# A change to a kernel

A Trainium2 kernel in Tile. Each change is traced through the code before it is run; then its result is given, and at the end why.

## The inputs

From the reference program:

~~~python
D_MODEL = 1024
BATCH = 1
SEQ = 512
DEPTH = 2
DEC_BATCH = 1
DEC_SEQ = 256
PAST_LEN = 128
GRID_W = 64
HEAD_DIM = 64
D_FF = 2752
NORM_EPS = 1e-6
ROPE_THETA = 10000.0
Q_BLOCK = 128
NA_HEADS = 8
NA_WIN_ROWS = 8
NA_WIN_COLS = 16
MLA_HEADS = 8
MLA_Q_RANK = 384
MLA_KV_RANK = 256
MLA_NOPE_DIM = 64
MLA_ROPE_DIM = 32
MLA_V_DIM = 64
GQA_HEADS = 16
GQA_KV_HEADS = 4
N_EVEN = (DEPTH + 1) // 2
N_ODD = DEPTH // 2
NA_WIDTH = NA_HEADS * HEAD_DIM
AB_IN_WIDTH = 3 * NA_WIDTH + MLA_Q_RANK + MLA_KV_RANK + MLA_ROPE_DIM
AB_OUT_WIDTH = NA_WIDTH + MLA_HEADS * MLA_V_DIM
C_OUT_WIDTH = GQA_HEADS * HEAD_DIM
C_IN_WIDTH = C_OUT_WIDTH + 2 * GQA_KV_HEADS * HEAD_DIM
kernel_name = "hybrid_grid_encoder_na_mla_gqa"
_drawn_inputs = setup_inputs
def setup_inputs(seed: int = 0) -> dict:
    key = jax.random.key(seed)
    ks = jax.random.split(key, 24)
    def dense(k, shape, fan_in):
        return jax.random.normal(k, shape, jnp.float32) * (fan_in ** -0.5)
    def gain(k, shape):
        return 1.0 + 0.02 * jax.random.normal(k, shape, jnp.float32)
    return {
        "x_prompt": jax.random.normal(ks[0], (BATCH, SEQ, D_MODEL), jnp.float32),
        "x_sample": jax.random.normal(ks[1], (DEC_BATCH, DEC_SEQ, D_MODEL), jnp.float32),
        "norm_ffn1": gain(ks[2], (DEPTH, D_MODEL)),
        "ffn1_wg": dense(ks[3], (DEPTH, D_MODEL, D_FF), D_MODEL),
        "ffn1_wu": dense(ks[4], (DEPTH, D_MODEL, D_FF), D_MODEL),
        "ffn1_wd": dense(ks[5], (DEPTH, D_FF, D_MODEL), D_FF),
        "norm_mix": gain(ks[6], (DEPTH, D_MODEL)),
        "ab_w_in": dense(ks[7], (N_EVEN, D_MODEL, AB_IN_WIDTH), D_MODEL),
        "ab_na_bias": 0.02 * jax.random.normal(ks[8], (N_EVEN, NA_HEADS, 2 * NA_WIN_ROWS - 1, 2 * NA_WIN_COLS - 1), jnp.float32),
        "ab_q_norm": gain(ks[9], (N_EVEN, MLA_Q_RANK)),
        "ab_w_uq": dense(ks[10], (N_EVEN, MLA_Q_RANK, MLA_HEADS * (MLA_NOPE_DIM + MLA_ROPE_DIM)), MLA_Q_RANK),
        "ab_kv_norm": gain(ks[11], (N_EVEN, MLA_KV_RANK)),
        "ab_w_ukv": dense(ks[12], (N_EVEN, MLA_KV_RANK, MLA_HEADS * (MLA_NOPE_DIM + MLA_V_DIM)), MLA_KV_RANK),
        "ab_w_out": dense(ks[13], (N_EVEN, AB_OUT_WIDTH, D_MODEL), AB_OUT_WIDTH),
        "c_w_in": dense(ks[14], (N_ODD, D_MODEL, C_IN_WIDTH), D_MODEL),
        "c_q_norm": gain(ks[15], (N_ODD, HEAD_DIM)),
        "c_k_norm": gain(ks[16], (N_ODD, HEAD_DIM)),
        "c_w_out": dense(ks[17], (N_ODD, C_OUT_WIDTH, D_MODEL), C_OUT_WIDTH),
        "norm_ffn2": gain(ks[18], (DEPTH, D_MODEL)),
        "ffn2_wg": dense(ks[19], (DEPTH, D_MODEL, D_FF), D_MODEL),
        "ffn2_wu": dense(ks[20], (DEPTH, D_MODEL, D_FF), D_MODEL),
        "ffn2_wd": dense(ks[21], (DEPTH, D_FF, D_MODEL), D_FF),
        "final_norm": gain(ks[22], (D_MODEL,)),
    }
def setup_inputs(seed=0):
    import zlib
    import numpy as np
    out = dict(_drawn_inputs(seed))
    spreads = {}
    factors = {'norm_ffn1': 4.479,
     'norm_mix': 8.0,
     'ab_na_bias': 8.0,
     'ab_q_norm': 8.0,
     'ab_kv_norm': 8.0,
     'c_q_norm': 8.0,
     'c_k_norm': 8.0,
     'norm_ffn2': 5.111,
     'final_norm': 2.825}
    for name, (base, spread) in spreads.items():
        noise = np.random.default_rng([zlib.crc32(name.encode()), seed]).standard_normal(out[name].shape)
        drawn = base * np.exp(spread * noise) if base else spread * noise
        out[name] = __import__('jax').numpy.asarray(drawn.astype(out[name].dtype))
    for name, factor in factors.items():
        out[name] = (out[name] * factor).astype(out[name].dtype)
    return out
~~~

## The kernel

This version passes the check below. Parts that the changes do not touch are left out, as marked.

~~~python
from collections import deque
from contextlib import ExitStack
import numpy as np
import concourse.bass as bass
import concourse.tile as tile
from concourse import mybir
from concourse.masks import make_identity
F32 = mybir.dt.float32
F32R = mybir.dt.float32r
AF = mybir.ActivationFunctionType
ALU = mybir.AluOpType
AX = mybir.AxisListType
E = mybir.EngineType
NOSYNC = mybir.DependencyInfo(mybir.DependencyClass.NoSync, mybir.DependencyReason.DATA)
P = 128
D = 1024
KT = D // P
DFF = 2752
NP_, NS = 512, 256
T = NP_ + NS
# ... lines 21 to 23 left out
HD = 64
NAH, MH, GH, GKV = 8, 8, 16, 4
QR, KVR, ROPE = 384, 256, 32
MD = HD + ROPE
BP, BS = 63, 127
TH = T // 2
HALVES = (slice(0, TH), slice(TH, T))
NEG = -1e30
def f32(ap):
    return ap.bitcast(F32)
# ... lines 34 to 47 left out
        self.k, self.pool, self.tag, self.bufs = k, pool, tag, bufs
        self.todo, self.raw, self.ready = deque(), deque(), deque()
# ... lines 50 to 52 left out
    def entry(self, load, prepare):
        self.todo.append((load, prepare))
    def fetch(self, n):
        while len(self.raw) < n and len(self.raw) < len(self.todo):
            self.raw.append(self.todo[len(self.raw)][0]())
# ... lines 58 to 61 left out
    def get(self, ahead=0):
        self.prefetch(1 + ahead)
        return self.ready.popleft()
# ... lines 65 to 88 left out
class Kernel:
    def __init__(self, tc, ctx, I):
        self.tc, self.nc, self.ctx, self.I = tc, tc.nc, ctx, I
        nc = self.nc
        self.const = ctx.enter_context(tc.tile_pool(name="const", bufs=1))
        self.dram = ctx.enter_context(tc.tile_pool(name="dram", bufs=1, space=bass.MemoryType.DRAM))
# ... lines 95 to 107 left out
        self.wp = ctx.enter_context(tc.tile_pool(name="w", bufs=3))
        self.gu = Weights(self, self.wp, "gu", 4)
# ... lines 110 to 112 left out
    def pool(self, name, bufs=1, side="left", **kw):
        return self.tc.tile_pool(name=name, bufs=bufs, side=side, reuse_waits="tile", **kw)
    def psum_pool(self, name, bufs=1):
        return self.tc.tile_pool(name=name, bufs=bufs, space=bass.MemoryType.PSUM, reuse_waits="tile")
    def other(self):
        return "left" if self.side == "right" else "right"
    def load_weight(self, parts, rows, n):
        raw = self.wp.tile([P, 1024], F32, tag="raw", name="raw")
        for view, src in parts(raw):
            self.nc.sync.dma_start(out=view, in_=src)
        return raw
    def split_weight(self, pool, tag, bufs, raw, rows, n):
        nc = self.nc
        hi = pool.tile([P, 1024], F32R, tag=tag + "h", name=tag + "h", bufs=bufs)
        lo = pool.tile([P, 1024], F32R, tag=tag + "l", name=tag + "l", bufs=bufs)
# ... lines 128 to 132 left out
        nc.scalar.copy(out=h, in_=r)
# ... lines 134 to 142 left out
    def open_next(self, kind, first=False):
        self.hpool = ExitStack()
        p = self.hpool.enter_context(self.pool("hp", side=self.side))
        if kind == "f":
            self.comb = {n: [p.tile([P, KT // 2, TH], F32R, name=f"{n}{q}") for q in "hl"] for n in ("b11", "b21")}
# ... lines 148 to 151 left out
    def open_x(self, first=False):
# ... lines 153 to 156 left out
        self.ss = p.tile([P, T], F32, name="ss")
# ... lines 158 to 160 left out
    def load_x(self, src, psum, stage, gain):
        nc = self.nc
        raws, g = [], None
# ... lines 164 to 171 left out
        for i, raw in enumerate(raws):
            c = slice(i * P, (i + 1) * P)
            for half in range(2):
                ps = psum.tile([P, 512], F32, tag="ps", name="ps")
# ... lines 176 to 186 left out
                self.norm_half(0, psum.tile([P, 512], F32, tag="ps", name="ps"), g)
# ... lines 188 to 193 left out
    def raw_stats(self, stage, raw, i):
        if i == 0:
            self.ms = self.const.tile([P, TT], F32, tag="ms", name="ms", bufs=2)
        sq = stage.tile([P, D], F32, name="xsq")
        self.nc.scalar.activation(out=sq, in_=raw, func=AF.Square, accum_out=self.ms[:, i:i + 1])
    def rstd(self, ms, a=0, b=TT, src=None):
        nc = self.nc
        nc.vector.tensor_scalar(out=ms[:, a:b], in0=ms[:, a:b] if src is None else src, scalar1=1.0 / D, scalar2=EPS, op0=ALU.mult, op1=ALU.add)
        nc.gpsimd.tensor_tensor(out=self.rc[:, a:b], in0=ms[:, a:b], in1=self.expo[:, a:b], op=ALU.pow)
    def spread(self, j, gain, q):
        nc = self.nc
        x, h, l = (t[:, j, HALVES[q]] for t in (self.x, self.h, self.l))
        nc.scalar.activation(out=h, in_=x, func=AF.Copy, scale=gain[:, j:j + 1])
        nc.vector.scalar_tensor_tensor(out=l, in0=x, scalar=gain[:, j:j + 1], in1=f32(h), op0=ALU.mult, op1=ALU.subtract)
        self.square(j, q)
    def square(self, j, q):
        nc = self.nc
        c = HALVES[q]
        if j == 0:
            nc.scalar.activation(out=self.ss[:, c], in_=self.x[:, j, c], func=AF.Square)
# ... lines 214 to 221 stand in the diff
        nc = self.nc
        rr = self.rstd_rows(q, ps)
        x = self.xn[q]
        for j in range(KT):
            nc.vector.scalar_tensor_tensor(out=x[:, j], in0=self.x[:, j, HALVES[q]], scalar=gain[:, j:j + 1], in1=rr,
                                           op0=ALU.mult, op1=ALU.mult)
            if j % 2:
                n, m = f"b{j // 4 + 1}{q + 1}", j % 4
                hi, lo = (t[:, m - 1:m + 1] for t in self.comb[n])
                nc.scalar.copy(out=hi, in_=x[:, j - 1:j + 1])
                nc.vector.tensor_tensor(out=lo, in0=x[:, j - 1:j + 1], in1=f32(hi), op=ALU.subtract)
    def combine(self, n, out, a, b):
        nc = self.nc
        nc.vector.tensor_tensor(out=out, in0=a, in1=b, op=ALU.subtract)
        hi, lo = self.comb[n]
        nc.scalar.copy(out=hi, in_=out)
        nc.vector.tensor_tensor(out=lo, in0=out, in1=f32(hi), op=ALU.subtract)
    def rstd_cols(self, ps, tiles=range(TT), exact=True):
# ... lines 240 to 242 left out
            sh = self.xp.tile([P, T], F32R, tag="sq", name="ssh", bufs=2)
            sl = self.xp.tile([P, T], F32R, tag="sq", name="ssl", bufs=2)
# ... lines 245 to 255 left out
    def rstd_rows(self, q, ps):
# ... lines 257 to 262 left out
        nc.vector.tensor_tensor(out=rl, in0=rc, in1=f32(rh), op=ALU.subtract)
        ident = self.ident.rearrange("p (o c) -> p o c", o=1).broadcast_to([P, n, P])
        for m, r in enumerate((rh, rl)):
            d = self.xp.tile([P, n, P], F32R, tag="sq", name="diag", bufs=2)
            nc.vector.tensor_tensor(out=d, in0=ident, in1=f32(r).rearrange("p (t o) -> p t o", o=1).broadcast_to([P, n, P]), op=ALU.mult)
            nc.tensor.matmul(ps[:, :TH], self.onesr, d.rearrange("p t c -> p (t c)"), start=m == 0, stop=m == 1)
        return ps[:, :TH]
    def gains(self, name, row):
        g = self.const.tile([P, KT], F32, name=f"g_{name}_{row}")
        with self.nc.allow_non_contiguous_dma(reason="a small vector onto partitions"):
            self.nc.sync.dma_start(out=g, in_=self.I[name][row].rearrange("(j p) -> p j", p=P))
        return g
    NS = 20
# ... lines 276 to 281 stand in the diff
        cols = lambda w, t: w.rearrange("(k p) f -> p k f", p=P)[:, :, t * P:(t + 1) * P]
        def both(raw, ws=(wg, wu)):
            r = raw.rearrange("p (k s c) -> p k s c", k=KT, s=2)
            return [(r[:, :, s, :], w.rearrange("(k p) f -> p k f", p=P)[:, :, nf * P:]) for s, w in enumerate(ws)]
        whole = lambda src: lambda raw: [(raw.rearrange("p (k c) -> p k c", k=KT), src)]
        for w in (wg, wu):
            self.gu.plan(whole(cols(w, self.NS)), P, 1024)
        self.gu.plan(both, P, 1024)
        for t in range(self.NS):
            self.plan_up(F, t, [whole(cols(w, t)) for w in (wg, wu)])
        F.tq = [self.dram.tile([7, P, 2, TH], F32, name=f"tq{n}_{q}") for q in range(self.NS // 4)]
        F.rest = [self.dram.tile([P, T], F32, name=f"rest{n}_{q}") for q in range(2)]
        F.wd = wd
        for i in self.DOWN:
            if i == 0:
                self.plan_rest(wd)
                continue
            for q in range(self.NS // 4):
# ... lines 300 to 329 stand in the diff
    def load_block(self, tile, F, q, a, b):
        for m, src in enumerate(self.down_block(F.wd, q, a, b)):
            self.nc.sync.dma_start(out=tile[:, 512 * m:512 * m + 512], in_=src)
        return tile
    def plan_down(self, F, i, q):
        nc = self.nc
        tt = nc.vector.tensor_tensor
        new = lambda: self.wp.tile([P, 1024], F32, tag="raw", name="raw")
        def stash(which, a, b):
            t = F.stash.tile([P, 1024], F32, name=f"{which}{q}")
# ... lines 340 to 356 stand in the diff
            def load():
                if q < 2:
                    stash("A", 1, 1)
# ... lines 360 to 374 stand in the diff
        self.gu.plan(lambda raw: [(raw[:64, :], wd[a + P:, :]), (raw[64:, :], wd[a + P:, :])], P, -64)
    def mm3h(self, out, wh, wl, xh, xl, start, stop, more=False):
        nc = self.nc
        pairs = [(wh, xh), (wh, xl)] + ([(wl, xh)] if wl is not None else [])
        for n, (w, x) in enumerate(pairs):
            mm = nc.tensor.matmul(out, w, x, start=start and n == 0, stop=stop and n == len(pairs) - 1, skip_group_check=more)
        self.last_mm = mm.ins
    def ffn(self, n, gain, kind, done, after, final, jobs):
# ... lines 383 to 388 stand in the diff
            with ExitStack() as cb:
                p = cb.enter_context(self.pool("combb", side=other))
                for m in ("b22", "t1", "t2", "t3"):
                    self.comb[m] = [p.tile([P, KT // 2, TH], F32R, name=f"{m}{q}") for q in "hl"]
                self.comb["b12"] = [p.tile([P, KT // 2, TH], F32R, tag=f"bt{q}", name=f"b12{q}") for q in "hl"]
                psp = cb.enter_context(self.psum_pool("fps", 8))
                self.ffn_up(F, p, psp, gain)
            self.hpool.close()
            if kind == "final":
                self.open_x()
                final = self.open_final(ctx, final)
            else:
                self.open_next(kind)
            self.ffn_down(F, ctx, done, after, final, jobs)
    def ffn_up(self, F, cpool, psp, gain):
        nc = self.nc
        x = self.xn
        psum = lambda: psp.tile([P, 512], F32, tag="ps", name="ps")
        comb = self.comb
        lo, hi = slice(0, KT // 2), slice(KT // 2, KT)
        us = [self.gu.get(2 - i) for i in range(3)]
        with ExitStack() as cx:
            ep = cx.enter_context(self.pool("rest", side=self.side))
            for q in range(2):
                half = lambda name: ep.tile([P, TH], F32, name=name)
                pss = []
                for i, (wh, wl) in enumerate(us):
                    ps = psum()
                    pss.append(ps)
                    for k in range(KT):
                        w = slice(k * P, (k + 1) * P)
                        bh, bl = (t[:, k % 4] for t in comb[f"b{k // 4 + 1}{q + 1}"])
# ... lines 421 to 426 left out
                nc.scalar.activation(out=g, in_=pss[0][:, :TH], func=AF.Silu)
                nc.vector.tensor_tensor(out=act, in0=pss[1][:, :TH], in1=g, op=ALU.mult)
                nc.sync.dma_start(out=F.rest[0][:, HALVES[q]], in_=act)
                g, act, u2 = half("rg2"), half("ract2"), half("ru2")
                nc.scalar.activation(out=g[:64], in_=pss[2][:64, :TH], func=AF.Silu)
                nc.vector.tensor_copy(out=u2[64:], in_=pss[2][64:, :TH])
                nc.scalar.copy(out=u2[:64], in_=u2[64:])
                nc.vector.tensor_tensor(out=act[:64], in0=g[:64], in1=u2[:64], op=ALU.mult)
                nc.sync.dma_start(out=F.rest[1][:64, HALVES[q]], in_=act[:64])
                if q == 0:
                    b = lambda i, j: x[j - 1][:, (lo, hi)[i - 1]]
# ... lines 438 to 440 left out
        comb["t4"] = [cpool.tile([P, KT // 2, TH], F32R, tag=f"bt{q}", name=f"t4{q}") for q in "hl"]
        self.combine("t4", x[0][:, hi], x[0][:, hi], x[1][:, hi])
        self.xpool.close()
# ... lines 444 to 497 stand in the diff
        tu = self.tu
        def load(src, n):
            t = ring.tile([P, T], F32, tag="traw", name="traw", bufs=2)
            if n == T:
                nc.sync.dma_start(out=t.rearrange("p (m c) -> p m c", m=2), in_=src)
            elif n > 0:
                nc.sync.dma_start(out=t[:, :n], in_=src)
            else:
                for a in (0, 64):
                    nc.sync.dma_start(out=t[a:a + 64, :-n], in_=src)
            return t
        def split(t, n):
            th = ring.tile([P, T], F32R, tag="th", name="th", bufs=2)
            tl = ring.tile([P, T], F32R, tag="tl", name="tl", bufs=2)
            nc.scalar.copy(out=th[:, :n], in_=t[:, :n])
            nc.vector.tensor_tensor(out=tl[:, :n], in0=t[:, :n], in1=f32(th[:, :n]), op=ALU.subtract)
            return th, tl
        rests = 0
        for i in self.DOWN + (0,):
            if i == 0:
# ... lines 518 to 520 left out
                tu.entry(lambda c=c: load(F.rest[1][:64, c], -TH), lambda t: split(t, TH))
            else:
                for q in range(self.NS // 4):
                    tu.entry(lambda i=i, q=q: load(F.tq[q][self.TROW[i]], T), lambda t: split(t, T))
    ADDS = {1: [(0, 0)], 4: [(1, 0)], 5: [(1, 1), (0, 1)], 2: [(0, 0)], 6: [(0, 1)], 7: [(1, 1), (1, 0)], 3: [(0, 1)]}
    def ffn_down(self, F, ctx, done, after, final, jobs):
        nc = self.nc
        gu, tu, x = self.gu, self.tu, self.x
        NQ = self.NS // 4
        F.stash = ctx.enter_context(self.pool("stash", side=self.other()))
        F.A, F.C = {}, {}
        misc = ctx.enter_context(self.pool("misc", side=self.other())).tile([P, T], F32, name="misc") if jobs else None
        psp = ctx.enter_context(self.psum_pool("dps", 2))
        new = lambda tag: psp.tile([P, 1024], F32, tag=tag, name=tag)
        for j in range(KT):
            nc.sync.dma_start(out=x[:, j], in_=self.xscr[j])
        def add(ps, js, c, w=TH, per=512):
            n = len(js)
            v = ps.rearrange("p (b c) -> p b c", c=per)[:, :n, :w]
            xs = x[:, js[0]:js[0] + n, c]
# ... lines 541 to 556 stand in the diff
            if q and final is not None:
                for i in range(TT // 2, TT):
                    ps = new("x")
                    c = slice(i * P - TH, i * P - TH + P)
                    for j in range(KT):
                        w, o = slice(j * P, (j + 1) * P), ps[:, j * P:(j + 1) * P]
                        self.mm3h(o, wh[:, w], wl[:, w], ah[:, c], al[:, c], True, False)
                        self.mm3h(o, sh[:, w], None, bh[:, c], bl[:, c], False, True)
                    add(ps, range(KT), slice(i * P, (i + 1) * P), P, P)
                    final(i, new("y"))
                return
            for j0 in range(0, KT, 2):
                ps = new("x")
                for j in (j0, j0 + 1):
                    w, o = slice(j * P, (j + 1) * P), ps[:, (j - j0) * 512:(j - j0) * 512 + TH]
                    self.mm3h(o, wh[:, w], wl[:, w], ah[:, :TH], al[:, :TH], True, False)
                    self.mm3h(o, sh[:, w], None, bh[:, :TH], bl[:, :TH], False, True)
                add(ps, (j0, j0 + 1), HALVES[q])
                if done is not None:
# ... lines 576 to 581 stand in the diff
                continue
            banks = chain if i in (1, 6, 7) else [new("y" if i == 3 else "x") for _ in range(2)]
            for q in product(i, banks, i not in (6, 7)):
                if i == 3:
                    if final is not None and q > 0 and q < 4:
# ... lines 587 to 594 stand in the diff
        p = ctx.enter_context(self.pool("fin", side=self.side))
        gb = p.tile([P, D], F32, name="gb")
        nc.sync.dma_start(out=gb, in_=self.I["final_norm"].rearrange("(o d) -> o d", o=1).broadcast_to([P, D]))
        ms = p.tile([P, TT], F32, name="fms")
        def leave(i, ps):
            for j in range(KT):
                nc.tensor.transpose(ps[:, j * P:(j + 1) * P], self.x[:, j, i * P:(i + 1) * P], self.ident)
            y = p.tile([P, D], F32, tag="y", name="y", bufs=3)
            sq = p.tile([P, D], F32, tag="ysq", name="ysq", bufs=2)
            nc.scalar.activation(out=sq, in_=ps, func=AF.Square, accum_out=ms[:, i:i + 1])
            self.rstd(ms, i, i + 1)
            nc.vector.tensor_tensor(out=y, in0=ps, in1=gb, op=ALU.mult)
            for c in (slice(0, 512), slice(512, 1024)):
# ... lines 608 to 622 left out
    def proj(self, i, us, n, out, k0=0, k1=KT):
        nc = self.nc
        s = slice(i * P, (i + 1) * P)
        for k in range(k0, k1):
            wh, wl = us[k // 4]
# ... lines 628 to 636 left out
        return self.pj.tile([P, 512], F32, tag=self.tq_tag, name="tq", bufs=1)
# ... lines 638 to 664 left out
    def proj_chunks(self, groups, age, first=False):
        for group in groups:
            us = {}
            for pair in range(3):
                for c, (n, post, key) in enumerate(group):
# ... lines 670 to 686 left out
                    if first:
                        first = False
# ... lines 689 to 698 left out
    def attention(self, heads, fill, rate, poll, lead=6, pbufs=9, late=False, start_fill=1400):
        nc = self.nc
        pool = self.ap_
        of = pool.tile([P, T], F32, name="of")
        S = [(i, n) for i, h in enumerate(heads) for n in range(h.ns)]
        TS = [(i, n) for i, h in enumerate(heads) for n in range(h.ns)]
        st, uses, outs = {}, {}, {}
        self.sums = sums = {}
# ... lines 707 to 731 left out
        def s_step():
# ... lines 733 to 746 left out
            src = ps
            if bias is not None:
                for a, b, bt in bias:
                    nc.vector.tensor_tensor(out=pt[:, a:b], in0=ps[:, a:b], in1=bt, op=ALU.add)
                src = pt
# ... lines 752 to 808 left out
        def leave(h, o, moves):
            k, half = divmod(h.slot, 2)
            mine, its = slice(half * HD, half * HD + HD), slice((1 - half) * HD, (1 - half) * HD + HD)
            if not late and k not in sums:
                sums[k] = pool.tile([P, T], F32, tag="osum", name="osum", bufs=2)
# ... lines 814 to 843 left out
    def bias_tables(self, n, misc):
# ... lines 845 to 847 left out
        raw = misc[:rows * NAH, :cells]
        for r in range(rows):
            d = nc.sync.dma_start(out=raw[r * NAH:(r + 1) * NAH],
                                  in_=self.I["ab_na_bias"][0][:, 7 - r:7 - r + rows].rearrange("h a c -> h (a c)"))
            self.after_product(d)
# ... lines 853 to 858 stand in the diff
            nc.scalar.copy(out=tv[:, pad + a:pad + a + m], in_=rv[:, a:a + m])
            d = self.dram.tile([rows, NAH, ln, w * rows], F32, name=f"nbd_{name}{w}")
            nc.sync.dma_start(out=d.rearrange("r h l x -> (r h) l x"),
                              in_=t[:, o:o + w * rows].rearrange("q (o x) -> q o x", o=1).broadcast_to([rows * NAH, ln, w * rows]))
            self.nb.append(d)
    def rope_tables(self, misc):
# ... lines 865 to 867 left out
        tab, out = (self.xp.tile([P, T], F32, tag="sq", name="tab", bufs=2).rearrange("p (t s d) -> p t s d", t=TT, s=2)
                    for _ in range(2))
        g = misc[:, :2 * HD].rearrange("p (m d) -> p m d", m=2)
        gs = misc[:, 2 * HD:6 * HD].rearrange("p (m s d) -> p m s d", m=2, s=2)
# ... lines 872 to 877 stand in the diff
        nc.vector.tensor_copy(out=gs[:, :, 1, H2:], in_=g[:, :, :H2])
        for m, o in enumerate((out, tab)):
            nc.gpsimd.tensor_tensor(out=o, in0=tab, in1=gs[:, m].rearrange("p (o s) d -> p o s d", o=1)
                                    .broadcast_to([P, TT, 2, HD]), op=ALU.mult)
# ... lines 882 to 884 left out
    def load_bias(self, head):
# ... lines 886 to 892 left out
        for out, src in ((b[:, 0], win(p, PR, BP, 16, 31 - 8, 16, 256)),
# ... lines 894 to 913 left out
    def post_qk(self, u):
        nc = self.nc
        def post(pair, v):
# ... lines 917 to 919 left out
            for t in range(2):
                i = 2 * pair + t
                hl = self.npr.tile([P, 4, 4, HD], F32R, tag="hl", name="hl", bufs=2)
# ... lines 923 to 958 left out
    def latent_chunks(self, M):
        nc = self.nc
        for c in range(2):
            us = [self.gu.get() for _ in range(3)]
            for i in range(TT):
# ... lines 964 to 966 left out
                first = c == 0 and i < 2
# ... lines 968 to 1011 left out
    def split_v(self, hi, lo, i, v):
        nc = self.nc
        src = v.rearrange("p (a d) -> p a d", d=HD)
# ... lines 1015 to 1078 left out
            self.rstd_cols(p.tile([P, 512], F32, name="st"))
        self.xpool.close()
    def out_operand(self, fill, order, bufs, bounce=True):
        nc = self.nc
        self.ot = ExitStack()
        S = Obj()
        S.pool, S.done, S.todo, S.split, S.late, S.polls = None, set(), list(order), deque(), deque(), 0
# ... lines 1086 to 1097 left out
        def split(tail=False):
            _, k, t = S.split.popleft()
            eng = nc.vector if tail else nc.gpsimd
            s, r = t[:, 0], t[:, 1]
            eng.tensor_tensor(out=s, in0=s, in1=r, op=ALU.add)
            if S.pool is not None:
                nc.scalar.copy(out=self.o[:, k, 1], in_=s)
                eng.tensor_tensor(out=self.o[:, k, 0], in0=s, in1=f32(self.o[:, k, 1]), op=ALU.subtract)
                return
            nc.scalar.copy(out=r.bitcast(F32R), in_=s)
            eng.tensor_tensor(out=s.bitcast(F32R), in0=s, in1=r, op=ALU.subtract)
            nc.sync.dma_start(out=self.oscr[k], in_=t)
            S.late.append(k)
# ... lines 1111 to 1147 left out
        self.lq, self.clock, self.flip, self.held, self.spare_banks = deque(), 0, 0, 0, False
# ... lines 1149 to 1203 left out
    def open_mla(self, M, ctx, side):
# ... lines 1205 to 1207 left out
        NQ, NKV = QR // P, KVR // P
# ... lines 1209 to 1219 left out
        def prep(i):
            c = self.cat[:, i]
            cn = mp.tile([P, QR + KVR], F32, tag="cn", name="cn", bufs=1)
            s = mp.tile([P, 4], F32, tag="cs", name="cs", bufs=3)
            nc.scalar.activation(out=cn[:, :QR], in_=c[:, :QR], func=AF.Square, accum_out=s[:, 0:1])
            nc.scalar.activation(out=cn[:, QR:], in_=c[:, QR:QR + KVR], func=AF.Square, accum_out=s[:, 1:2])
            nc.vector.tensor_scalar(out=s[:, 0:1], in0=s[:, 0:1], scalar1=1.0 / QR, scalar2=EPS, op0=ALU.mult, op1=ALU.add)
            nc.vector.tensor_scalar(out=s[:, 1:2], in0=s[:, 1:2], scalar1=1.0 / KVR, scalar2=EPS, op0=ALU.mult, op1=ALU.add)
            nc.gpsimd.tensor_tensor(out=s[:, 2:4], in0=s[:, 0:2], in1=self.expo[:, 0:2], op=ALU.pow)
            nc.gpsimd.tensor_scalar(out=s[:, 2:3], in0=s[:, 2:3], scalar1=float(MD ** -0.5), scalar2=1.0, op0=ALU.mult, op1=ALU.mult)
            for m, (a, b) in enumerate(((0, QR), (QR, QR + KVR))):
                nc.vector.scalar_tensor_tensor(out=c[:, a:b], in0=c[:, a:b], scalar=s[:, 2 + m:3 + m], in1=gb[:, a:b],
                                               op0=ALU.mult, op1=ALU.mult)
            x = c[:, QR + KVR:]
            r = mp.tile([P, 2, ROPE], F32, tag="krt", name="krt", bufs=2)
            self.rotate(r[:, 0], r[:, 1], x, rope[:, i, 0], rope[:, i, 1], H2)
            nc.vector.tensor_tensor(out=r[:, 0], in0=r[:, 0], in1=r[:, 1], op=ALU.add)
            nc.vector.tensor_copy(out=kr[:, i, 0], in_=r[:, 0])
            nc.vector.tensor_tensor(out=kr[:, i, 1], in0=r[:, 0], in1=f32(kr[:, i, 0]), op=ALU.subtract)
            def transposes():
                tok = slice(i * P, (i + 1) * P)
                for a, b in ((0, NQ), (NQ, NQ + NKV)):
                    ps = gps.tile([P, 512], F32, tag="gt", name="gc", bufs=2)
                    for m in range(a, b):
                        nc.tensor.transpose(ps[:, (m - a) * P:(m - a + 1) * P], c[:, m * P:(m + 1) * P], self.ident)
                    pv = ps.rearrange("p (m t) -> p m t", t=P)[:, :b - a]
                    nc.scalar.copy(out=cth[:, a:b, tok], in_=pv)
                    nc.vector.tensor_tensor(out=ctl[:, a:b, tok], in0=pv, in1=f32(cth[:, a:b, tok]), op=ALU.subtract)
                    yield 330
            self.later(transposes())
        M.prep = prep
# ... lines 1251 to 1266 left out
        def product(out, us, n, per, base, count, tok):
            for m in range(count):
                wh, wl = us[m // per]
                c = slice((m % per) * n, (m % per + 1) * n)
                for a, w, first, last in ((cth, wh, m == 0, False), (cth, wl, False, False), (ctl, wh, False, m == count - 1)):
                    mm = nc.tensor.matmul(out, a[:, base + m, tok], w[:, c], start=first, stop=last)
                yield 500
            M.end = mm.ins
# ... lines 1275 to 1346 left out
    def mixer_gqa(self):
# ... lines 1348 to 1350 left out
        self.lq, self.clock, self.flip, self.held, self.spare_banks = deque(), 0, 0, 0, True
        H2 = HD // 2
        order = list(range(KT))
        with ExitStack() as ps, ExitStack() as ctx:
            self.pj = ps.enter_context(self.psum_pool("pj"))
            S = Obj()
# ... lines 1357 to 1412 left out
                            hl = gp.tile([P, 4, 4, HD], F32R, tag="hl", name="hlk", bufs=2)
# ... lines 1414 to 1419 left out
                        hl = gp.tile([P, 2, 4, 2, HD], F32R, tag="hl", name="hlq", bufs=2)
# ... lines 1421 to 1469 left out
            def head(h):
                class Head:
                    need = ("q", h // 4)
                    slot, ns = h, 5
                    def load(self):
# ... lines 1475 to 1495 left out
    def out_proj(self, order):
# ... lines 1497 to 1499 left out
        with self.psum_pool("ops", 4) as psp:
            new = lambda: psp.tile([P, 1024], F32, tag="ps", name="ps")
# ... lines 1502 to 1509 left out
            def add(j, q, ps):
                c = HALVES[q]
                nc.vector.tensor_tensor(out=self.x[:, j, c], in0=ps, in1=self.x[:, j, c], op=ALU.add)
                self.done(j, q)
# ... lines 1514 to 1541 left out
def network(tc, I, O, stages):
    with ExitStack() as ctx:
        k = Kernel(tc, ctx, I)
        k.F = {}
# ... lines 1546 to 1565 left out
        def after_for(n):
            def f(step, psum):
                if step == 0:
                    k.rstd_cols(psum(), range(TT // 2), exact=False)
                elif step == 1:
                    k.norm_half(0, psum(), gain[n])
            return f if stages[n][0] == "f" else None
        def view(dram, n, t):
# ... lines 1574 to 1576 left out
        def final(i):
            return view(O["y_prompt"], NP_, i) if i < NP_ // P else view(O["y_sample"], NS, i - NP_ // P)
        def first(i):
            return view(I["x_prompt"], NP_, i) if i < NP_ // P else view(I["x_sample"], NS, i - NP_ // P)
        with k.psum_pool("lps", 4) as psp, k.pool("load", side=k.other()) as stage:
            g = lambda kind, name, l: k.gains("norm_" + name if kind == "f" else "norm_mix", l)
# ... lines 1583 to 1589 stand in the diff
        if any(s[0] == "c" for s in stages):
            jobs += [k.rope_tables]
        k.has_rc = True
        for n, (kind, name, l) in enumerate(stages):
            last = n + 1 == len(stages)
            k.done = None if last else done_for(n + 1)
            k.after = None if last else after_for(n + 1)
            if kind == "f":
                k.ffn(n, gain[n], "final" if last else stages[n + 1][0], k.done, k.after, final if last else None, jobs)
                jobs = []
            elif kind == "ab":
# ... lines 1601 to 1615 left out
    arrays, I, O = {}, {}, {}
# ... lines 1617 to 1620 left out
        I[name] = nc.dram_tensor(f"in_{name}_dram", a.shape, mybir.dt.from_np(a.dtype), kind="ExternalInput").ap()
# ... lines 1622 to 1627 left out
~~~

## The check

Each version is built for the chip and then run in the instruction-level simulator with its race detector on. The run must end, and the outputs must be finite and agree with the reference within bounds. A version can fail by a data race, a semaphore race, a deadlock, NaN or inf, wrong values, a read of memory that it has not written, or a refusal by the build. The simulator fills memory that was never written with NaN and refuses most reads of bytes that still belong to an earlier tile. Tile gives a tile its slot at its first write; tiles of one tag take their slots in the order in which the code first writes them, while other ready work may be reordered; a deadlock over slots is found when the kernel is built.

## Change 1, to the kernel above

~~~diff
--- before.py
+++ after.py
@@ -214,8 +214,7 @@
         else:
             sq = self.xp.tile([P, T], F32, tag="sq", name="sq", bufs=2)
             nc.scalar.activation(out=sq[:, c], in_=self.x[:, j, c], func=AF.Square)
-            eng = nc.vector if j == KT - 1 else nc.gpsimd
-            eng.tensor_tensor(out=self.ss[:, c], in0=self.ss[:, c], in1=sq[:, c], op=ALU.add)
+            nc.vector.tensor_tensor(out=self.ss[:, c], in0=self.ss[:, c], in1=sq[:, c], op=ALU.add)
     def spill(self, j, q):
         self.nc.sync.dma_start(out=self.xscr[j][:, HALVES[q]], in_=self.x[:, j, HALVES[q]])
     def norm_half(self, q, ps, gain):
@@ -276,6 +275,12 @@
     OPS = {1: "b11", 2: "b21", 3: "b22", 4: "t4", 5: "t1", 6: "t2", 7: "t3"}
     def split(self, raw, n=1024):
         return self.split_weight(self.wp, "gu", 4, raw, P, n)
+    def split_high(self, raw, pool=None, tag="gu", bufs=4, n=1024):
+        hi, lo = ((pool or self.wp).tile([P, n], F32R, tag=tag + q, name=tag + q, bufs=bufs) for q in "hl")
+        self.nc.scalar.copy(out=hi, in_=raw)
+        return hi, lo
+    def split_low(self, raw, u):
+        self.nc.vector.tensor_tensor(out=u[1], in0=raw, in1=f32(u[0]), op=ALU.subtract)
     def plan_ffn(self, n, wg, wu, wd):
         nf = DFF // P
         F = self.F[n] = Obj()
@@ -300,30 +305,15 @@
                 self.plan_down(F, i, q)
         self.plan_rest(wd)
     def plan_up(self, F, t, views):
-        nc = self.nc
-        st = []
-        def sums():
-            g, u = st
-            H = 512
-            tt = nc.vector.tensor_tensor
-            tt(out=u[:, H:], in0=u[:, :H], in1=u[:, H:], op=ALU.add)
-            tt(out=u[:, :H], in0=g[:, :H], in1=u[:, :H], op=ALU.subtract)
-            tt(out=g[:, :H], in0=u[:, H:], in1=g[:, :H], op=ALU.subtract)
-            tt(out=g[:, H:], in0=g[:, H:], in1=g[:, :H], op=ALU.subtract)
-            return self.split(g)
         def load():
             g = self.load_weight(views[0], P, 1024)
             if t == 0:
-                st.extend((g, self.load_weight(views[1], P, 1024)))
-                return
+                return g, self.load_weight(views[1], P, 1024)
             u = F.evac.tile([P, 1024], F32, tag="rawu", name="rawu", bufs=2)
             for view, src in views[1](u):
-                nc.sync.dma_start(out=view, in_=src)
-            st.extend((g, u))
-        self.gu.entry(load, lambda _: self.split(st[0]))
-        self.gu.entry(lambda: None, lambda _: self.split(st[1][:, 512:], 512))
-        self.gu.entry(lambda: None, lambda _: sums())
-        self.gu.entry(lambda: None, lambda _: self.split(st[1]))
+                self.nc.sync.dma_start(out=view, in_=src)
+            return g, u
+        self.gu.entry(load, lambda raw: raw)
     DOWN = (1, 4, 5, 2, 6, 7, 0, 3)
     def down_block(self, wd, q, a, b):
         return [wd[(4 * q + 2 * m + b - 1) * P:(4 * q + 2 * m + b) * P, 512 * (a - 1):512 * a] for m in range(2)]
@@ -340,17 +330,20 @@
             getattr(F, which)[q] = self.load_block(t, F, q, a, b)
             return t
         def s1(raw):
-            A, C = F.A[q], F.C[q]
-            tt(out=C, in0=raw, in1=C, op=ALU.add)
-            u = self.split(C)
-            tt(out=C, in0=C, in1=A, op=ALU.subtract)
-            tt(out=A, in0=A, in1=raw, op=ALU.subtract)
-            return u
+            tt(out=F.C[q], in0=raw, in1=F.C[q], op=ALU.add)
+            return self.split(F.C[q])
+        def s2(_):
+            tt(out=F.C[q], in0=F.C[q], in1=F.A[q], op=ALU.subtract)
+            return self.split(F.C[q])
+        def s3(raw):
+            tt(out=raw, in0=F.A[q], in1=raw, op=ALU.subtract)
+            return self.split(raw)
         def s4(raw):
             tt(out=raw, in0=raw, in1=F.C[q], op=ALU.subtract)
             return self.split(raw)
+        block = lambda a, b: lambda: self.load_block(new(), F, q, a, b)
         if i == 1 and q < 2:
-            self.gu.entry(lambda: self.load_block(new(), F, q, 1, 1), self.split)
+            self.gu.entry(block(1, 1), self.split)
         elif i == 1:
             self.gu.entry(lambda: stash("A", 1, 1), self.split)
         elif i == 4:
@@ -360,15 +353,15 @@
                 return stash("C", 2, 2)
             self.gu.entry(load, self.split)
         elif i == 5:
-            self.gu.entry(lambda: self.load_block(new(), F, q, 2, 1), s1)
+            self.gu.entry(block(2, 1), s1)
         elif i == 2:
-            self.gu.entry(lambda: self.load_block(new(), F, q, 1, 2), self.split)
+            self.gu.entry(block(1, 2), self.split)
         elif i == 6:
-            self.gu.entry(lambda: F.C[q], self.split)
+            self.gu.entry(lambda: None, s2)
         elif i == 7:
-            self.gu.entry(lambda: F.A[q], self.split)
+            self.gu.entry(block(2, 1), s3)
         else:
-            self.gu.entry(lambda: self.load_block(new(), F, q, 1, 2), s4)
+            self.gu.entry(block(1, 2), s4)
     def plan_rest(self, wd):
         a = self.NS * P
         self.gu.plan(lambda raw: [(raw, wd[a:a + P, :])], P, 1024)
@@ -383,6 +376,7 @@
         F = self.F[n]
         other = self.other()
         with ExitStack() as ctx:
+            ctx.enter_context(self.tc.manual_schedule(engines={E.PE, E.DVE, E.Activation}))
             ring = ctx.enter_context(self.pool("ring", side=other))
             self.tu = Weights(self, ring, "t", 2)
             self.plan_acts(F, ring)
@@ -444,54 +438,122 @@
         with ExitStack() as cx:
             ep = F.evac = cx.enter_context(self.pool("evac", side=self.side))
             tt = nc.vector.tensor_tensor
-            prev = None
-            for t in range(self.NS):
-                def product(i, unit, o, ps, first=True):
-                    wh, wl = unit
-                    bh, bl = comb[self.OPS[i]]
-                    for k in range(KT // 2):
-                        w = slice(o + k * P, o + (k + 1) * P)
-                        self.mm3h(ps[:, :TH], wh[:, w], wl[:, w], bh[:, k], bl[:, k], first and k == 0, k == KT // 2 - 1, not first)
-                def copy(ps, name):
-                    c = ep.tile([P, TH], F32, tag=name, name=name, bufs=2)
-                    nc.scalar.copy(out=c, in_=ps[:, :TH])
-                    return c
+            H = 512
+            raws = {}
+            U = {}
+            def prep(t, n):
+                if t >= self.NS:
+                    return
+                if n == 0:
+                    raws[t] = self.gu.get()
+                    self.gu.fetch(1)
+                g, u = raws[t]
+                sub = lambda out, a, b: tt(out=out, in0=a, in1=b, op=ALU.subtract)
+                if n == 0:
+                    U[t, "a"] = self.split_high(g)
+                elif n == 1:
+                    self.split_low(g, U[t, "a"])
+                elif n == 2:
+                    U[t, "d"] = self.split_high(u[:, H:], ep, "gd", 2, H) if t else self.split_high(u[:, H:], n=H)
+                elif n == 3:
+                    self.split_low(u[:, H:], U[t, "d"])
+                elif n == 4:
+                    tt(out=u[:, H:], in0=u[:, :H], in1=u[:, H:], op=ALU.add)
+                elif n == 5:
+                    sub(u[:, :H], g[:, :H], u[:, :H])
+                elif n == 6:
+                    sub(g[:, :H], u[:, H:], g[:, :H])
+                elif n == 7:
+                    sub(g[:, H:], g[:, H:], g[:, :H])
+                elif n == 8:
+                    U[t, "c"] = self.split_high(g)
+                elif n == 9:
+                    self.split_low(g, U[t, "c"])
+                elif n == 10:
+                    U[t, "b"] = self.split_high(u)
+                elif n == 11:
+                    self.split_low(u, U[t, "b"])
+            def product(i, unit, o, ps, first=True):
+                wh, wl = unit
+                bh, bl = comb[self.OPS[i]]
+                for k in range(KT // 2):
+                    w = slice(o + k * P, o + (k + 1) * P)
+                    self.mm3h(ps[:, :TH], wh[:, w], wl[:, w], bh[:, k], bl[:, k], first and k == 0, k == KT // 2 - 1, not first)
+            def copy(ps, name):
+                c = ep.tile([P, TH], F32, tag=name, name=name, bufs=2)
+                nc.scalar.copy(out=c, in_=ps[:, :TH])
+                return c
+            acts = {}
+            def act_up(t, y, g):
+                acts[t] = act = ep.tile([P, 2, TH], F32, tag="act", name="act", bufs=3)
+                tt(out=act[:, 0], in0=y[:, :TH], in1=g[:, :TH], op=ALU.mult)
+            def act_gate(t, c22, g):
+                tt(out=acts[t][:, 1], in0=c22, in1=g[:, TH:], op=ALU.mult)
+                if t % 2 == 0:
+                    nc.sync.dma_start(out=F.tq[t // 4][0][:, t // 2 % 2], in_=acts[t][:, 0])
+                else:
+                    nc.sync.dma_start(out=F.tq[t // 4][1:3, :, t // 2 % 2].rearrange("i p c -> p i c"), in_=acts[t])
+            def sums(t, n):
+                if t < 1 or t % 2 == 0:
+                    return
+                b1, b2 = acts[t - 1], acts[t]
+                if n == 0:
+                    acts["s"] = ep.tile([P, 4, TH], F32, tag="tl", name="tl", bufs=2)
+                tl = acts["s"]
+                a, b = ((b1[:, 1], b1[:, 0]), (b2[:, 1], tl[:, 0]), (b2[:, 1], b1[:, 1]), (b2[:, 0], tl[:, 1]))[n]
+                tt(out=tl[:, n], in0=a, in1=b, op=ALU.subtract)
+                if n == 3:
+                    nc.sync.dma_start(out=F.tq[t // 4][3:7, :, t // 2 % 2].rearrange("i p c -> p i c"), in_=tl)
+            for n in range(9):
+                prep(0, n)
+            last = None
+            for t in range(self.NS + 1):
+                if t == self.NS:
+                    act_up(t - 1, *last[:2])
+                    act_gate(t - 1, *last[1:][::-1])
+                    for n in range(4):
+                        sums(t - 1, n)
+                    break
                 y, b, c = psum(), psum(), psum()
                 g = ep.tile([P, T], F32, tag="g", name="g", bufs=2)
-                act = ep.tile([P, 2, TH], F32, tag="act", name="act", bufs=3)
-                ua = self.gu.get(2)
-                product(1, ua, 0, y)
+                if last:
+                    act_up(t - 1, *last[:2])
+                    act_gate(t - 1, *last[1:][::-1])
+                prep(t, 9)
+                prep(t, 10)
+                product(1, U[t, "a"], 0, y)
                 a1 = copy(y, "a1")
-                ud = self.gu.get(2)
-                product(2, ua, 512, b)
+                prep(t, 11)
+                sums(t - 1, 0)
+                product(2, U[t, "a"], H, b)
                 tt(out=g[:, :TH], in0=b[:, :TH], in1=a1, op=ALU.add)
-                uc = self.gu.get(2)
-                product(6, uc, 0, y, False)
+                prep(t + 1, 0)
+                prep(t + 1, 1)
+                prep(t + 1, 2)
+                sums(t - 1, 1)
+                product(6, U[t, "c"], 0, y, False)
                 u2 = copy(y, "u2")
-                ub = self.gu.get(2)
-                product(5, ub, 512, c)
+                prep(t + 1, 3)
+                prep(t + 1, 4)
+                sums(t - 1, 2)
+                product(5, U[t, "b"], H, c)
                 p5 = copy(c, "p5")
-                product(7, ub, 0, y, False)
+                prep(t + 1, 5)
+                prep(t + 1, 6)
+                sums(t - 1, 3)
+                product(7, U[t, "b"], 0, y, False)
                 c22 = ep.tile([P, TH], F32, tag="c22", name="c22", bufs=2)
                 tt(out=c22, in0=y[:, :TH], in1=p5, op=ALU.add)
-                product(3, uc, 512, c, False)
+                prep(t + 1, 7)
+                product(3, U[t, "c"], H, c, False)
+                if t:
+                    prep(t + 1, 8)
                 tt(out=g[:, TH:], in0=c[:, :TH], in1=u2, op=ALU.add)
                 nc.scalar.activation(out=g, in_=g, func=AF.Silu)
-                product(4, ud, 0, y, False)
-                tt(out=act[:, 0], in0=y[:, :TH], in1=g[:, :TH], op=ALU.mult)
-                tt(out=act[:, 1], in0=c22, in1=g[:, TH:], op=ALU.mult)
-                q, m = t // 4, t // 2 % 2
-                if t % 2 == 0:
-                    nc.sync.dma_start(out=F.tq[q][0][:, m], in_=act[:, 0])
-                    prev = act
-                    continue
-                tl = ep.tile([P, 4, TH], F32, tag="tl", name="tl", bufs=2)
-                tt(out=tl[:, 0], in0=prev[:, 1], in1=prev[:, 0], op=ALU.subtract)
-                tt(out=tl[:, 1], in0=act[:, 1], in1=tl[:, 0], op=ALU.subtract)
-                tt(out=tl[:, 2], in0=act[:, 1], in1=prev[:, 1], op=ALU.subtract)
-                tt(out=tl[:, 3], in0=act[:, 0], in1=tl[:, 1], op=ALU.subtract)
-                nc.sync.dma_start(out=F.tq[q][1:3, :, m].rearrange("i p c -> p i c"), in_=act)
-                nc.sync.dma_start(out=F.tq[q][3:7, :, m].rearrange("i p c -> p i c"), in_=tl)
+                product(4, U[t, "d"], 0, y, False)
+                if not t:
+                    prep(t + 1, 8)
+                last = y, g, c22
     TROW = {1: 0, 2: 1, 3: 2, 5: 3, 6: 4, 7: 5, 4: 6}
     def plan_acts(self, F, ring):
         nc = self.nc
@@ -541,16 +603,16 @@
             nc.vector.scalar_tensor_tensor(out=xs, in0=v, scalar=0.5, in1=xs, op0=ALU.mult, op1=ALU.add)
         def product(i, banks, first):
             for q in range(NQ):
-                (wh, wl), (th, tl) = gu.get(2), tu.get(1)
+                (th, tl), (wh, wl) = tu.get(1), gu.get(2)
                 for j in range(4):
                     out = banks[j // 2][:, j % 2 * 512:j % 2 * 512 + TH]
                     for m in range(2):
                         w, c = slice(512 * m + P * j, 512 * m + P * j + P), slice(TH * m, TH * m + TH)
                         self.mm3h(out, wh[:, w], wl[:, w], th[:, c], tl[:, c], first and q + m == 0, q + m == NQ, not first)
+                    if q + 1 == NQ and j % 2:
+                        for r, c in self.ADDS[i]:
+                            add(banks[j // 2], [4 * r + j - 1, 4 * r + j], HALVES[c])
                 yield q
-            for b, ps in enumerate(banks):
-                for r, c in self.ADDS[i]:
-                    add(ps, [4 * r + 2 * b, 4 * r + 2 * b + 1], HALVES[c])
         def rest(q):
             (wh, wl), (sh, _) = gu.get(1), gu.get(1)
             (ah, al), (bh, bl) = tu.get(1), tu.get(1)
@@ -576,6 +638,7 @@
                     done(j0, q)
                     done(j0 + 1, q)
         chain = [new("y") for _ in range(2)]
+        running = None
         for i in self.DOWN:
             if i == 0:
                 rest(0)
@@ -587,8 +650,12 @@
                         final(q - 1, new("x"))
                     elif after is not None:
                         after(q, lambda: new("x"))
-                elif jobs and q == 4:
-                    jobs.pop(0)(misc)
+                elif jobs and q % 2 == 0:
+                    if running is None:
+                        running = jobs[0](misc)
+                    if next(running, True):
+                        running = None
+                        jobs.pop(0)
         rest(1)
     def open_final(self, ctx, out):
         nc = self.nc
@@ -853,6 +920,7 @@
         rv = raw.rearrange("q (a c) -> q c a", a=rows)
         t = self.xp.tile([P, T], F32, tag="sq", name="nb", bufs=2)[:rows * NAH]
         self.after_product(nc.gpsimd.memset(t[:, :width * rows], NEG))
+        yield
         for w, ln, o in ((width, lanes, 0), (31, 8, width * rows)):
             a, m, pad = (0, 31, 0) if o else (7, 16, (w - 31) // 2)
             tv = t[:, o:o + w * rows].rearrange("q (c k) -> q c k", k=rows)
@@ -872,6 +940,7 @@
         self.after_product(nc.sync.dma_start(out=tab, in_=self.I["rope_c"]))
         for m, name in enumerate(("c_q_norm", "c_k_norm")):
             self.after_product(nc.sync.dma_start(out=g[:, m], in_=self.I[name].broadcast_to([P, HD])))
+        yield
         nc.vector.tensor_scalar(out=g[:, 0], in0=g[:, 0], scalar1=0.125, scalar2=None, op0=ALU.mult)
         nc.vector.tensor_copy(out=gs[:, :, 0], in_=g)
         nc.vector.tensor_copy(out=gs[:, :, 1, :H2], in_=g[:, :, H2:])
@@ -1583,7 +1652,7 @@
             with tc.manual_schedule(engines={E.PE, E.DVE, E.Activation}):
                 gain = [k.load_x(first, psp, stage, lambda: g(*stages[0]))]
             gain += [g(*s) for s in stages[1:]]
-            k.gu.fetch(3)
+            k.gu.fetch(2)
         k.nb, jobs = [], []
         if any(s[0] == "ab" for s in stages):
             jobs += [lambda m: k.bias_tables(0, m), lambda m: k.bias_tables(1, m)]
~~~

### Trace

1. The diff, hunk by hunk.
 - `square`: the add into `self.ss` moves from GpSimd to VectorE.
 - `split_high`/`split_low`: halves of a split, tags `guh`/`gul` (4 slots) or `gdh`/`gdl` (2).
 - `plan_up`: one entry per t instead of four.
 - `plan_down`: `s1`, `s2`, `s3` replace the single `s1`; i = 7 reloads block (2,1) into `raw`.
 - `ffn`: `manual_schedule(engines={E.PE, E.DVE, E.Activation})` over all of up and down.
 - `ffn_up`: explicit placement by `prep`, `act_up`, `act_gate`, `sums`; pool `evac` gains `gd`.
 - `ffn_down`: `tu.get(1)` before `gu.get(2)`, adds moved into the last q, jobs become generators.
 - `fetch(3)` becomes `fetch(2)`.

2. `square`. All operands are SBUF, fp32, starting at partition 0, legal on VectorE. `ss[:, c]` is first written by the ScalarE Square at j = 0. Closed.

3. `prep` arithmetic. For each t the old chain was u2 = u1+u2, u1 = g1-u1, g1 = u2-g1, g2 = g2-g1. `prep` 4 to 7 write the same four. Units a and d are read from the raw tiles at 0 to 3, before the overwrites. Products 1,2 take a; 6,3 take c; 5,7 take b; 4 takes d, as before. Closed.

4. Do the `guh` slots ever wait on a later instruction? Order: three rest units 0,1,2, then a0=3, d0=4, c0=5, b0=6, a1=7, c1=8, b1=9, a2=10.
 - a1 takes a0's slot; `prep(1, 0)` stands after products 1 and 2 of t = 0.
 - c1 takes d0's slot; `if not t: prep(t + 1, 8)` stands after `product(4, ...)`.
 - From t = 1 on, c(t+1) takes a(t)'s slot, whose two products are emitted earlier in that trip, and a(t+1) takes b(t-1)'s.
 - At t = 19 `prep(20, n)` returns.
 The `gul` sequence is the same.

5. Raw slots, three: rest r0..r2, g0, u0, g1, g2. g2 takes g0's slot, and `prep(0, 9)`, its last reader, is emitted before `prep(1, 0)` fetches. `rawu` has two: u(t+2) takes u(t)'s, last read by `prep(t, 11)`, emitted earlier. At t = 19 the fetch reaches `block(1, 1)` for q = 0, needing only `new()`. Closed.

6. Delayed activations. `last = y, g, c22`; `last[1:][::-1]` is (c22, g), matching `act_gate`. `act` has three slots: act 3 (trip 4) takes act 0's, whose last reader `sums(1, 1..2)` ran in trip 2. The four `tl` differences equal the old ones. Trip 20 finishes act 19 and its four sums. PSUM has 8 banks at three per trip, y being held one extra trip. This part orders well.

7. `plan_down`. `s1` leaves C = raw + C; `s2` makes C - A; `s3` makes A - raw from a fresh (2,1); `s4` subtracts C. DOWN runs 5, 2, 6, 7, 0, 3, so A stays unmodified until `s3` and C is final before `s4`. Closed.

8. Space: `gd` adds 2 x 2 x 2 KiB = 8 KiB to `evac`. The const pool and parts of hp are left out, so the total cannot be formed.

9. Jobs: `next(running, True)` gives None at a `yield` and True at the end, so each job is popped once. Six products with q = 0, 2, 4 give 18 turns, enough for three two-part jobs.

10. The manual schedule now covers `ffn_down`. Do slots in `tu` wait on later work? `split` allocates `th` and `tl` with `bufs=2`; hi is `nc.scalar.copy`, low is `nc.vector.tensor_tensor`. In `product`, `tu.get(1)` makes two units ready: unit q+1 takes unit q-1's slot, whose matmuls are already emitted. Inside products this holds.

11. `rest(0)`: `(ah, al), (bh, bl) = tu.get(1), tu.get(1)`. `get(1)` calls `prefetch(2)`, whose body is left out; the name and `popleft` show that it fills `ready` to two.
 - After product 7's q = 4, `ready` holds a.
 - First get: b is prepared in q4's slot, its matmuls emitted; a is popped, b stays.
 - Second get: `ready` has one, so the next entry is prepared. `plan_acts` goes on past i = 0 to i = 3, so it is i = 3, q = 0, called c.
 - c's `th` and `tl` come two after a's, so they need a's slots. No matmul of `rest(0)` reading `ah`/`al` has been emitted yet.

12. Does that block, or does PE run past it? At that point ScalarE's next instruction is c's `th` copy, and VectorE's is c's `tl` subtract, which reads `th` and itself needs a's `tl` slot. Both wait for the last matmul on a. PE, with q = 0 and so the plain path, loops j0 = 0, 2, 4, 6, each with `ps = new("x")`. `psp` has two slots per tag. j0 = 0 and 2 can run, their slots freed by adds emitted earlier. j0 = 4 needs the slot of j0 = 0, released only by `add(ps, (j0, j0 + 1), HALVES[q])`, a VectorE instruction written after c's `tl`. With VectorE held to code order, it stands behind that subtract.

13. The cycle: c's `tl` on VectorE waits for a's release; a's release waits for PE's j0 = 6; PE's j0 = 4 waits for the add of j0 = 0; that add waits behind c's `tl`. Before the change `ffn` held no manual schedule, so the add could be placed ahead of the split. The `gu` tags do not close a cycle here: two units taken plus one ready is three of four slots.

14. Does another line close it? The reordered `tu.get(1), gu.get(2)` is in `product`, not in `rest`; the `get(1)` pair in `rest` stands unchanged. `rest(1)` has no later `tu` entry, so only `rest(0)` is hit, in the first ffn. The only escape would be a cap inside the unprinted `prefetch`.

15. Weighing: up-projection order, arithmetic and slots hold. The strongest finding is the slot cycle in `rest(0)`: with the three engines in code order it occurs on every schedule, and the build finds it. The forecast is a deadlock, with the left-out `prefetch` as the remaining doubt.

Verdict before the run: it deadlocks (chance of passing: 22 in 100).

### Result

The version deadlocked.

~~~text
DeadlockException: Deadlock detected!
Tile th_4418 (needed by I-4420, InstTensorCopy from kernel.py::574) is waiting for a slot of tag 'th' (without tag= or offset=, a tile's tag is its name) of pool 'ring' (bufs=2); all of that tag's slots are held by th_4362, th_4412.
Tile traw_4564 (needed by I-4565, InstDMACopy from kernel.py::564) is waiting for a slot of tag 'traw' (without tag= or offset=, a tile's tag is its name) of pool 'ring' (bufs=2); all of that tag's slots are held by traw_4416, traw_4518.
Tile raw_4608 (needed by I-4609, InstDMACopy from kernel.py::322) is waiting for a slot of tag 'raw' (without tag= or offset=, a tile's tag is its name) of pool 'w' (bufs=3); all of that tag's slots are held by raw_4524, raw_4532, raw_4570.
Tile x_4468 (needed by I-4469, InstMatmult from kernel.py::373) is waiting for a slot of tag 'x' (without tag= or offset=, a tile's tag is its name) of pool 'dps' (bufs=2); all of that tag's slots are held by x_4422, x_4444.
If the tiles on a line above must be live at the same time, raise bufs= for their tag or give some of them another tag.
  line 1693, in kernel: with tile.TileContext(nc, schedule_with_timeline_sim=True) as tc:
~~~

## Trying a fix

Steps 11 to 13 found this fault. `th_4362` and `th_4412` fill `bufs=2` of `ring`, and `th_4418` is the third unit prepared early; `x_4468` waits behind `x_4422` and `x_4444`, as step 12 counted. The second `tu.get` must prepare nothing ahead.

~~~diff
--- before.py
+++ after.py
@@ -616,5 +616,5 @@
         def rest(q):
             (wh, wl), (sh, _) = gu.get(1), gu.get(1)
-            (ah, al), (bh, bl) = tu.get(1), tu.get(1)
+            (ah, al), (bh, bl) = tu.get(1), tu.get()
             if q and final is not None:
                 for i in range(TT // 2, TT):
~~~

The first get leaves the second unit in `ready`, so `tu.get()` should only pop it. The next `split` then comes from `tu.get(1)` of product 3, after every matmul of `rest(0)`, so both `th` and `tl` slots can be freed. `rest(1)` gains the same order. No space is added and the `gu` order stays. The risks are the left-out `prefetch` and a second fault, in space or slot order, that this deadlock hid. Chance of passing: 82 in 100.

The patched version passed the check.

The run confirms the patch, which was not run on a chip. It cures the fault and, as far as the printed lines show, gives up only the preparation of one `tu` unit ahead of the matmuls of `rest(0)`. In `rest(1)`, of which the try says that it gains the same order, no later `tu` entry is left, so there was no further unit to prepare ahead before the patch either. The try's "must prepare nothing ahead" is too strong: a third slot for `th` and `tl` would likely serve, if `ring` has room. That `tu.get()` only pops rests on the left-out `prefetch`. No hunk of the change was tested alone.

## Why change 1 failed

A tile takes its slot at its first write, and tiles of one tag do so in code order, by the check's description. That a manual schedule holds its engines to code order is not stated there; it fits the passing kernel, whose `rest` has the same `get` pair. There `ffn` had no manual schedule, so the adds could go ahead of the split.

On a chip. The build stops while the instructions are being ordered, so no program exists and nothing reaches a chip.

The trace in hindsight. Steps 10 to 13 decided it. The `add` behind the split, which the message does not name, is read from the code.

Step 6 is false in "whose last reader `sums(1, 1..2)`": `sums(1, 1)` reads act 1 and `tl`, so the last arithmetic reader of act 0 is `sums(1, 2)`. The conclusion stands. Step 5's "u(t+2) takes u(t)'s" is false for t = 0: u0 stands in `raw`, as that step itself lists, so u2 takes a `rawu` slot that nothing held before, and g3 takes the slot of u0 after `prep(0, 11)`. Its conclusion stands too.

Steps 11 and 14 rested on the left-out body of `prefetch`. The first result settles that doubt, since a third `th` tile was requested while two were held. Step 8 left the space total open; the patched version builds and passes.

To carry over. When engines are newly put under a manual schedule, count each look-ahead `get` against its tag's `bufs`, and check that no split waiting for a slot stands, on an engine held to code order, before an instruction that the slot's release needs.
